# A change to a kernel

A Trainium2 kernel in raw Bass. Each change is traced through the code before it is run; then its result is given, and at the end why.

## The inputs

From the reference program:

~~~python
D_MODEL = 1024
BATCH = 1
SEQ = 1024
DEPTH = 1
MIX_WIDTH = D_MODEL
HEAD_GROUP_DIM = 64
MLA_HEADS = 8
MLA_NOPE_DIM = 64
MLA_ROPE_DIM = 32
MLA_V_DIM = HEAD_GROUP_DIM
MLA_Q_RANK = 256
MLA_KV_RANK = 128
ROPE_THETA = 10000.0
Q_BLOCK = 128
HYENA_CHANNELS = MIX_WIDTH - MLA_HEADS * MLA_V_DIM
HYENA_GROUPS = HYENA_CHANNELS // HEAD_GROUP_DIM
HYENA_ORDER = 2
SHORT_CONV = 3
FILTER_BANDS = 16
FILTER_EMB = 2 * FILTER_BANDS + 1
FILTER_HIDDEN = 64
DECAY_TARGET = 1e-2
FAST_DECAY_PCT = 0.3
SLOW_DECAY_PCT = 1.5
MAX_DECAY = math.log(DECAY_TARGET) / FAST_DECAY_PCT
MIN_DECAY = math.log(DECAY_TARGET) / SLOW_DECAY_PCT
N_GROUPS = MLA_HEADS + HYENA_GROUPS
IN_COLS = MLA_Q_RANK + MLA_KV_RANK + MLA_ROPE_DIM + (HYENA_ORDER + 1) * HYENA_CHANNELS
IN_SPLITS = (MLA_Q_RANK, MLA_Q_RANK + MLA_KV_RANK, MLA_Q_RANK + MLA_KV_RANK + MLA_ROPE_DIM)
FFN_HIDDEN = 2816
FFN_RES = 0.5
EPS = 1e-6
kernel_name = 'hymba_mla_hyena_macaron'
~~~

The reference program's inputs, by name, type and shape:

~~~text
x: float32 [1, 1024, 1024]
ffn1_norm_g: float32 [1, 1024]
ffn1_w_gate: float32 [1, 1024, 2816]
ffn1_w_up: float32 [1, 1024, 2816]
ffn1_w_down: float32 [1, 2816, 1024]
mix_norm_g: float32 [1, 1024]
w_in: float32 [1, 1024, 1952]
q_norm_g: float32 [1, 256]
w_uq: float32 [1, 256, 768]
kv_norm_g: float32 [1, 128]
w_ukv: float32 [1, 128, 1024]
hyena_conv_w: float32 [1, 3, 1536]
hyena_conv_b: float32 [1, 1536]
filt_w1: float32 [1, 33, 64]
filt_b1: float32 [1, 64]
filt_w2: float32 [1, 64, 64]
filt_b2: float32 [1, 64]
filt_w3: float32 [1, 64, 2048]
filt_freq: float32 [1, 64]
hyena_d: float32 [1, 2, 512]
head_norm_g: float32 [1, 1024]
w_out: float32 [1, 1024, 1024]
ffn2_norm_g: float32 [1, 1024]
ffn2_w_gate: float32 [1, 1024, 2816]
ffn2_w_up: float32 [1, 1024, 2816]
ffn2_w_down: float32 [1, 2816, 1024]
final_norm_g: float32 [1024]
~~~

## The kernel

This version passes the check below. Parts that the changes do not touch are left out, as marked.

~~~python
import math
from contextlib import ExitStack
import numpy as np
import concourse.bass as bass
import concourse.mybir as mybir
F32 = mybir.dt.float32
F32R = mybir.dt.float32r
ACT = mybir.ActivationFunctionType
ALU = mybir.AluOpType
AXX = mybir.AxisListType.X
P = 128
SEQ = 1024
D = 1024
KT = D // P
TT = SEQ // P
HALF = 512
FFN = 2816
EPS = 1e-6
Q_RANK, KV_RANK, ROPE = 256, 128, 32
HEADS, NOPE, VD = 8, 64, 64
QK = NOPE + ROPE
C = 512
HID = 64
# ... lines 24 to 28 left out
ds = bass.ds
# ... lines 30 to 34 left out
    hi = ((bits + 0x7FF + ((bits >> 12) & 1)) & 0xFFFFF000).astype(np.uint32).view(np.float32)
# ... lines 36 to 59 left out
    lo, hi = math.log(1e-2) / 1.5, math.log(1e-2) / 0.3
# ... lines 61 to 69 left out
class Chip:
    def __init__(self, nc, ctx):
        self.nc, self.sems = nc, []
        self.small_at = -(-nc.sbuf_base // 64) * 64
        self.small_end = self.small_at + 3072
        self.main = self.small_end
        self.ps = ctx.enter_context(nc.psum_tensor("ps", [P, 8 * HALF], F32))
    def at(self, name, kb, shape, dtype=F32):
        return self.nc.alloc_sbuf_tensor_at(name, shape, dtype, offset=self.main + int(kb * 1024))
# ... lines 79 to 86 left out
    def sem(self, name):
        self.sems.append(self.nc.alloc_semaphore(name=name))
        return self.sems[-1]
# ... lines 90 to 93 left out
    def bank(self, n, rows=P, cols=HALF):
        return self.ps[0:rows, n * HALF:n * HALF + cols]
    def pair(self, n, rows=P):
        return self.ps[0:rows, n * 2 * HALF:(n + 1) * 2 * HALF]
def three_pass(nc, outs, w_hi, w_lo, x_hi, x_lo, start, stop):
    for n, out in enumerate(outs):
        nc.tensor.matmul(out, w_hi, x_hi[n], start=start, stop=False)
        nc.tensor.matmul(out, w_hi, x_lo[n], start=False, stop=False)
    for n, out in enumerate(outs):
        last = nc.tensor.matmul(out, w_lo, x_hi[n], start=False, stop=stop)
    return last
def halves(x, k):
    return [x[:, k, 0:HALF], x[:, k, HALF:2 * HALF]]
class FeatureSplit:
    ADDED = KT - 2
    def __init__(self, chip, tag, src, gain, hi, lo, squares_kb, slots, root_kb, pair):
        self.nc, self.chip, self.src, self.gain, self.hi, self.lo, self.pair = chip.nc, chip, src, gain, hi, lo, pair
        self.slots = slots
        self.squares = chip.at(f"{tag}_squares", squares_kb, [P, slots, SEQ])
        self.rstd = chip.at(f"{tag}_rstd", root_kb, [P, SEQ])
        self.hi_ready, self.lo_ready = chip.sem(f"{tag}_hi_ready"), chip.sem(f"{tag}_lo_ready")
        self.squared, self.pair_added = chip.sem(f"{tag}_squared"), chip.sem(f"{tag}_pair_added")
        self.summed = chip.sem(f"{tag}_summed")
        self.rooted, self.rstd_ready = chip.sem(f"{tag}_rooted"), chip.sem(f"{tag}_rstd_ready")
    def scalar(self, act, k, src_ready, count):
        act.wait_ge(src_ready, count)
        self.round(act, k)
        self.square(act, k, src_ready, count)
    def round(self, act, k):
        self.nc.scalar.activation(self.hi[:, k, :], self.src[:, k, :], ACT.Copy,
                                  scale=self.gain[:, k:k + 1]).then_inc(self.hi_ready, 1)
    def square(self, act, k, src_ready, count):
        act.wait_ge(src_ready, count)
        if k >= self.slots:
            act.wait_ge(self.summed, (k - self.slots) // 2 + 1)
        self.nc.scalar.activation(self.squares[:, k % self.slots, :], self.src[:, k, :], ACT.Square).then_inc(self.squared, 1)
    def vector(self, dve, k):
        dve.wait_ge(self.hi_ready, k + 1)
        self.nc.vector.scalar_tensor_tensor(out=self.lo[:, k, :], in0=self.src[:, k, :], scalar=self.gain[:, k:k + 1],
                                            in1=self.hi[:, k, :].bitcast(F32), op0=ALU.mult,
                                            op1=ALU.subtract).then_inc(self.lo_ready, 1)
    def gpsimd(self, pool):
        for k in range(0, self.ADDED, 2):
            pool.wait_ge(self.squared, k + 2)
            a, b = self.squares[:, k % self.slots, :], self.squares[:, k % self.slots + 1, :]
            self.nc.gpsimd.tensor_tensor(a, a, b, ALU.add).then_inc(self.pair_added, 1)
    def tensor(self, pe, k):
        if k < self.ADDED:
            pe.wait_ge(self.pair_added, k // 2 + 1)
        else:
            pe.wait_ge(self.squared, k + 1)
        for n in range(2):
            last = self.nc.tensor.matmul(self.chip.bank(2 * self.pair + n), self.chip.ones[:, :],
                                         self.squares[:, k % self.slots, n * HALF:(n + 1) * HALF],
                                         start=(k == 0), stop=(k == KT - 1))
        last.then_inc(self.summed, 1)
    def root_of_mean(self, act):
        act.wait_ge(self.summed, KT // 2 + 1)
        self.nc.scalar.activation(self.rstd[:, :], self.chip.pair(self.pair), ACT.Sqrt, bias=self.chip.eps[:, 0:1],
                                  scale=1.0 / D).then_inc(self.rooted, 1)
    def invert(self, dve):
# ... lines 155 to 212 stand in the diff
    feat = chip.at("f_feat", 40, [EMB, SEQ])
    arg = chip.at("f_arg", 44, [HID, SEQ])
    turn = chip.at("f_turn", 48, [HID, SEQ])
    h1 = chip.at("f_h1", 52, [HID, SEQ])
# ... lines 217 to 236 left out
    hi_ready, lo_ready, absed, mag_ready, mag_summed = (s("f_hi_ready"), s("f_lo_ready"), s("f_absed"),
# ... lines 238 to 242 left out
    chip.spec_stored = spec_stored
# ... lines 244 to 262 left out
    with nc.Block() as block:
# ... lines 264 to 427 left out
        def _(dve):
# ... lines 429 to 448 left out
            for o in range(2):
                def mix(i, slot, o=o):
# ... lines 451 to 456 left out
                    done = nc.vector.tensor_tensor(mixd[slot][:, :, :], chip.pair(slot).rearrange("p (m c) -> p m c", m=2),
# ... lines 458 to 469 left out
                def low(i, slot, o=o):
                    dve.wait_ge(mixed, TT * o + i + 1)
                    dve.wait_ge(hi_ready, TT * o + i + 1)
                    nc.vector.tensor_tensor(at_tile(tap_lo, i), mixd[slot][:, :, :], at_tile(tap_hi, i).bitcast(F32),
                                            ALU.subtract).then_inc(lo_ready, 1)
# ... lines 475 to 521 left out
    def __init__(self, chip, tag, w_gate, w_up, w_down, xT, norm, kb):
        self.chip, self.nc, self.xT, self.norm = chip, chip.nc, xT, norm
        self.w_in = (w_gate, w_up)
        self.w_down = w_down
        self.wgu = [[[chip.at(f"{tag}_w{m}{s}{hl}", kb["wgu"] + 16 * s + 8 * m + 4 * hl, [P, KT, P], F32R) for hl in range(2)]
                     for m in range(2)] for s in range(2)]
        self.wd = [chip.at(f"{tag}_wd{hl}", kb["wd"] + 8 * hl, [P, 2, D], F32R) for hl in range(2)]
        self.gu_raw = [chip.at(f"{tag}_gu_raw{m}", kb["gu_raw"][m], [P, KT, 2 * P]) for m in range(2)]
        self.d_raw = chip.at(f"{tag}_d_raw", kb["d_raw"], [P, 2, D])
        self.h = [[chip.at(f"{tag}_h{g}{hl}", kb["h"] + 16 * g + 8 * hl, [P, 2, SEQ], F32R) for hl in range(2)]
                  for g in range(2)]
        self.h_whole = [chip.at(f"{tag}_h_whole{g}", kb["h"] + 16 * g + 8, [P, 2, SEQ]) for g in range(2)]
        self.gu_loaded, self.d_loaded = chip.sem(f"{tag}_gu_loaded"), chip.sem(f"{tag}_d_loaded")
        self.gu_hi, self.gu_ready = chip.sem(f"{tag}_gu_hi"), chip.sem(f"{tag}_gu_ready")
        self.d_hi, self.d_ready = chip.sem(f"{tag}_d_hi"), chip.sem(f"{tag}_d_ready")
        self.gate_done, self.up_done = chip.sem(f"{tag}_gate_done"), chip.sem(f"{tag}_up_done")
        self.gate_scaled, self.silu_done = chip.sem(f"{tag}_gate_scaled"), chip.sem(f"{tag}_silu_done")
        self.silu_scaled, self.h_made = chip.sem(f"{tag}_silu_scaled"), chip.sem(f"{tag}_h_made")
        self.h_hi, self.h_ready = chip.sem(f"{tag}_h_hi"), chip.sem(f"{tag}_h_ready")
        self.d_done, self.y_added = chip.sem(f"{tag}_d_done"), chip.sem(f"{tag}_y_added")
    def load_gu(self, sp, g, which=(0, 1)):
# ... lines 543 to 548 left out
    def round_gu(self, act, g, s, which=(0, 1)):
# ... lines 550 to 556 left out
    def rest_gu(self, dve, g, s, which=(0, 1)):
# ... lines 558 to 569 left out
    def run(self, split_here, after=None):
        nc, chip, STEPS, norm = self.nc, self.chip, self.STEPS, self.norm
# ... lines 572 to 759 left out
class ColumnWeights:
    def __init__(self, chip, tag, weights, raw_kb, split_kb):
        self.chip, self.nc, self.weights = chip, chip.nc, weights
        self.raw = [chip.at(f"{tag}_raw{s}", raw_kb + 4 * s, [P, KT, P]) for s in range(2)]
        self.split = [[chip.at(f"{tag}_split{s}{hl}", split_kb + 8 * s + 4 * hl, [P, KT, P], F32R) for hl in range(2)]
                      for s in range(2)]
        self.loaded = [chip.sem(f"{tag}_loaded{s}") for s in range(2)]
        self.hi, self.ready, self.used = chip.sem(f"{tag}_hi"), chip.sem(f"{tag}_ready"), chip.sem(f"{tag}_used")
    def load(self, sp, n, slot, col, cols=P):
        sp.dma_start(self.raw[slot][:, :, 0:cols],
                     self.weights.rearrange("(k p) c -> p k c", p=P)[:, :, ds(col, cols)]).then_inc(self.loaded[slot], 16)
    def round(self, act, n, slot, cols=P):
# ... lines 772 to 775 left out
    def rest(self, dve, n, slot, cols=P):
# ... lines 777 to 779 left out
    def product(self, pe, n, slot, outs, x_hi, x_lo, done, cols=P):
        pe.wait_ge(self.ready, n + 1)
        for k in range(KT):
            last = three_pass(self.nc, outs, self.split[slot][0][:, k, 0:cols], self.split[slot][1][:, k, 0:cols],
                              halves(x_hi, k), halves(x_lo, k), k == 0, k == KT - 1)
        last.then_inc(self.used, 1)
HEAD_TILES = 4
HY_TILES = 3 * C // P
class MixerInput:
    def __init__(self, norm, weights):
        self.norm, self.weights = norm, weights
def mixer_in_block(chip, xT, residual, w, norm, cq, ckv, kr, v_hi, v_lo, gates, conv_w, conv_b, hyena):
    nc = chip.nc
    x_hi, x_lo, rstd = norm.hi, norm.lo, norm.rstd
    spilled = chip.sem("m_spilled")
    padded = [chip.at(f"m_padded{s}", 144 + 4.25 * s, [P, SEQ + 2]) for s in range(2)]
    conv = [chip.at(f"m_conv{s}", 184 + 4 * s, [P, SEQ]) for s in range(2)]
# ... lines 797 to 802 stand in the diff
    def col(n):
        return n * P if n < 3 else Q_RANK + KV_RANK
    with nc.Block() as block:
        @block.sync
        def _(sp):
            sp.dma_start(residual, xT[:]).then_inc(spilled, 16)
            hyena.load_table(sp, 0)
            for n in range(2, HEAD_TILES):
                sp.wait_ge(w.ready, n - 1)
                w.load(sp, n, n % 2, col(n), ROPE if n == 3 else P)
# ... lines 813 to 818 left out
        def _(pe):
            for n in range(HEAD_TILES):
                cols = ROPE if n == 3 else P
                if n >= 2:
                    pe.wait_ge(evacuated, n - 1)
                elif n == 1:
                    pe.wait_ge(norm.rooted, 1)
                w.product(pe, n, n % 2, [chip.bank(2 * (n % 2), cols), chip.bank(2 * (n % 2) + 1, cols)],
                          x_hi, x_lo, None, cols)
            def product(j, slot):
                pe.wait_ge(evacuated, HY0 + j - 1)
                w.product(pe, HY0 + j, slot, [chip.bank(2 * slot), chip.bank(2 * slot + 1)], x_hi, x_lo, None)
            def turn(j, slot):
                pe.wait_ge(conv_step, 3 * (j + 1))
                if not isinstance(j, int) or j >= 2:
                    pe.wait_ge(settled, j - 1)
                for i in range(TT):
                    start = (i // 4) + 2 * P * (i % 4)
                    at = (2 + slot) * 2 * HALF + i * P
                    last = nc.tensor.transpose(chip.ps[:, at:at + P], conv[slot][:, start:start + 2 * P - 1:2],
# ... lines 839 to 847 stand in the diff
                product(j + 1, 1)
                turn(j, 0)
            turn(HY_TILES - 1, 1)
        @block.scalar
        def _(act):
# ... lines 853 to 858 stand in the diff
            def round_v(j, slot):
                act.wait_ge(turned, j + 1)
                nc.scalar.activation(v_hi[:, :, j * P:(j + 1) * P], chip.pair(2 + slot).rearrange("p (i c) -> p i c", i=TT),
# ... lines 862 to 867 stand in the diff
                w.round(act, HY0 + j + 1, 1)
                w.round(act, HY0 + j + 2, 0)
            w.round(act, N - 1, 1)
        @block.vector
        def _(dve):
# ... lines 873 to 875 left out
            norm.invert(dve)
            for n in range(HEAD_TILES):
# ... lines 878 to 880 left out
                if n == 3:
                    dve.wait_ge(kr_copied, 1)
                    nc.vector.tensor_tensor(kr[NOPE:QK, :], kr[NOPE:QK, :], rstd[NOPE:QK, :],
                                            ALU.mult).then_inc(evacuated, 1)
                else:
                    dst = (cq[:, 0, :], cq[:, 1, :], ckv[:, 0, :])[n]
# ... lines 887 to 907 left out
            def v_low(j, slot):
                dve.wait_ge(v_rounded, j + 1)
                nc.vector.tensor_tensor(v_lo[:, :, ds(j * P, P)], tokens(slot),
                                        v_hi[:, :, ds(j * P, P)].bitcast(F32), ALU.subtract).then_inc(settled, 1)
            def gate(j, slot, dst):
                dve.wait_ge(turned, j + 1)
                nc.vector.tensor_copy(dst, tokens(slot)).then_inc(settled, 1)
            def step(group, k, slot):
# ... lines 916 to 920 left out
                if group == 0:
                    v_low(j, slot)
                else:
# ... lines 924 to 931 stand in the diff
            for k in range(C // P):
                step(2, k, k % 2)
class Hyena:
# ... lines 935 to 939 left out
    def __init__(self, chip, dram):
        self.chip, self.nc, self.dram = chip, chip.nc, dram
        self.table = [chip.at(f"y_table{k}", kb, [P, TT // 2, 2, 2, P], F32R) for k, kb in enumerate((192, 144, 152))]
        self.table_loaded = [chip.sem(f"y_table_loaded{k}") for k in range(self.SLOTS)]
    def load_table(self, sp, n):
        kind, a, b = self.ORDER[n % self.UNITS]
        row = (a * (2 if kind == "f" else WT) + b) * P
        src = self.dram["fwd" if kind == "f" else "inv"]
        sp.dma_start(self.table[n % self.SLOTS][:].bitcast(F32), src[row:row + P, :]).then_inc(
            self.table_loaded[n % self.SLOTS], 16)
    def run(self, v_hi, v_lo, gates):
        chip, nc, dram, UNITS, STEPS = self.chip, self.nc, self.dram, self.UNITS, self.STEPS
# ... lines 952 to 1111 left out
def attention_block(chip, dram, cq, ckv, kr, attn):
    nc = chip.nc
    cq_hi, cq_lo = (chip.at(f"a_cq{h}", 8 * h, [P, 2, SEQ], F32R) for h in range(2))
    ckv_hi, ckv_lo = (chip.at(f"a_ckv{h}", 16 + 4 * h, [P, 1, SEQ], F32R) for h in range(2))
    v_all = chip.at("a_v_all", 24, [P, TT, HEADS * VD])
    v_head = [[chip.at(f"a_v{k}{h}", 40 + 4.5 * k + 2.25 * h, [P, TT, VD + 1], F32R) for h in range(2)] for k in range(2)]
    q_head = [[chip.at(f"a_q{k}{h}", 49 + 8 * k + 4 * h, [QK, SEQ], F32R) for h in range(2)] for k in range(2)]
    k_head = [[chip.at(f"a_k{k}{h}", 65 + 8 * k + 4 * h, [QK, SEQ], F32R) for h in range(2)] for k in range(2)]
    q_row = chip.at("a_q_row", 81, [QK, SEQ])
    swapped = chip.at("a_swapped", 85, [QK, SEQ])
    probs = [chip.at(f"a_probs{k}", 89 + 4 * k, [P, SEQ]) for k in range(2)]
    wq_raw = [chip.at(f"a_wq_raw{k}", 97 + 0.75 * k, [P, 2, QK]) for k in range(2)]
    wk_raw = [chip.at(f"a_wk_raw{k}", 98.5 + 0.25 * k, [P, NOPE]) for k in range(2)]
    wq = [[chip.at(f"a_wq{k}{h}", 99 + 1.5 * k + 0.75 * h, [P, 2, QK], F32R) for h in range(2)] for k in range(2)]
    wk = [[chip.at(f"a_wk{k}{h}", 102 + 0.5 * k + 0.25 * h, [P, NOPE], F32R) for h in range(2)] for k in range(2)]
    wv_raw = chip.at("a_wv_raw", 103, [P, HEADS * VD])
    wv = [chip.at(f"a_wv{h}", 105 + 2 * h, [P, HEADS * VD], F32R) for h in range(2)]
    out_t = [chip.at(f"a_out_t{k}", 109 + k, [VD + 1, 2 * P]) for k in range(2)]
# ... lines 1130 to 1144 stand in the diff
    q_out, k_out = s("a_q_out"), s("a_k_out")
    q_rowed, q_swapped, q_roped = s("a_q_rowed"), s("a_q_swapped"), s("a_q_roped")
    q_hi, q_ready, k_hi, k_ready, v_hi, v_ready = (s("a_q_hi"), s("a_q_ready"), s("a_k_hi"), s("a_k_ready"),
                                                   s("a_v_hi"), s("a_v_ready"))
# ... lines 1149 to 1153 left out
    R = slice(NOPE, QK)
    SCALE = QK ** -0.5
    T_Q, T_K = 1, 3
    def peeled(eng, step):
        step(0, 0)
        with by_two(eng, 1, HEADS - 1) as h:
            step(h, 1)
            step(h + 1, 0)
        step(HEADS - 1, 1)
    def is_last(h):
# ... lines 1164 to 1189 stand in the diff
                if not (isinstance(h, int) and h >= HEADS - 2):
                    sp.wait_ge(w_ready, 2 * (h + 1))
                    load(h + 2, slot)
                if not is_last(h):
# ... lines 1194 to 1196 left out
                step(h, 1)
                step(h + 1, 0)
            for h in range(HEADS - 3, HEADS):
# ... lines 1200 to 1216 stand in the diff
                    last = three_pass(nc, [chip.bank(2 * pair, QK), chip.bank(2 * pair + 1, QK)], wq[slot][0][:, k, :],
                                      wq[slot][1][:, k, :], halves(cq_hi, k), halves(cq_lo, k), k == 0, k == 1)
                last.then_inc(q_out, 1)
            def project_k(h, slot, pair):
                pe.wait_ge(w_ready, 2 * h + 2)
                three_pass(nc, [chip.bank(2 * pair, NOPE), chip.bank(2 * pair + 1, NOPE)], wk[slot][0][:, :],
                           wk[slot][1][:, :], halves(ckv_hi, 0), halves(ckv_lo, 0), True, True).then_inc(k_out, 1)
            def score(h, t, slot, pair):
                if is_first(h) and t == 0:
# ... lines 1226 to 1230 left out
                tok = slice(start, start + 2 * P - 1, 2)
# ... lines 1232 to 1235 left out
            def turn(h, t):
                g = TT * h + t
                pe.wait_ge(exped, g + 1)
                for half in range(2):
                    if not (is_first(h) and t == 0):
                        pe.wait_ge(pt_ready, 2 * g + half - 1)
                    for kt in range(4):
                        last = nc.tensor.transpose(chip.bank(4 + half)[:, kt * P:(kt + 1) * P],
                                                   probs[t % 2][:, (4 * half + kt) * P:(4 * half + kt + 1) * P],
                                                   chip.ident[:, :])
                    last.then_inc(turned, 1)
            def weigh(h, b, half, slot):
                blk = 4 * h + b
                if half == 0:
# ... lines 1250 to 1252 left out
                    if b == 0:
                        pe.wait_ge(v_ready, h + 1)
                    if not (is_first(h) and b < 2):
                        pe.wait_ge(out_stored, blk - 1)
                bank = chip.bank(6 + b % 2, VD + 1, 2 * P)
                for kt in range(4 * half, 4 * half + 4):
                    last = three_pass(nc, [bank], v_head[slot][0][:, kt, :], v_head[slot][1][:, kt, :],
# ... lines 1260 to 1262 left out
            def turn_out(h, b):
                pe.wait_ge(out_copied, 4 * h + b + 1)
                for u in range(2):
                    at = (6 + b % 2) * HALF + 2 * P + (VD + 2) * u
# ... lines 1267 to 1274 stand in the diff
                for t in range(TT):
                    last_head = is_last(h)
                    if t < TT - 1 or not last_head:
                        nxt = (h, t + 1, slot) if t < TT - 1 else (h + 1, 0, 1 - slot)
                        if t + 1 == 1:
                            if is_first(h):
# ... lines 1281 to 1283 left out
                        elif t == T_Q + 1 and not last_head:
# ... lines 1285 to 1308 left out
        def _(pool):
            for k in range(2):
                nc.gpsimd.memset(v_head[k][0][:, :, VD:VD + 1].bitcast(F32), 1.0).then_inc(ones_set, 1)
# ... lines 1312 to 1347 stand in the diff
                    act.wait_ge(k_out, h)
                nc.scalar.activation(wq[slot][0][:, :, :], wq_raw[slot][:, :, :], ACT.Copy).then_inc(w_hi, 1)
                nc.scalar.activation(wk[slot][0][:, :], wk_raw[slot][:, :], ACT.Copy).then_inc(w_hi, 1)
            def take_q(h, pair):
                act.wait_ge(q_out, h + 1)
                if not is_first(h):
                    act.wait_ge(q_ready, h)
                nc.scalar.activation(q_row[:, :], chip.pair(pair, QK), ACT.Copy, scale=SCALE).then_inc(q_rowed, 1)
            def round_k(h, slot, pair):
# ... lines 1357 to 1359 left out
                nc.scalar.activation(k_head[slot][0][0:NOPE, :], chip.pair(pair, NOPE), ACT.Copy).then_inc(k_hi, 1)
            def round_v(h, slot):
                if not (isinstance(h, int) and h < 2):
                    act.wait_ge(weighted, 4 * (h - 1))
                nc.scalar.activation(v_head[slot][0][:, :, 0:VD], v_all[:, :, ds(h * VD, VD)], ACT.Copy).then_inc(v_hi, 1)
# ... lines 1365 to 1367 left out
            def exponent(h, t):
# ... lines 1369 to 1373 left out
                nc.scalar.activation(probs[t % 2][:, :], chip.pair(pair), ACT.Exp,
                                     bias=chip.negmax[:, t % 2:t % 2 + 1]).then_inc(exped, 1)
            def round_pt(h, t):
# ... lines 1377 to 1380 left out
                for half in range(2):
                    act.wait_ge(turned, 2 * g + half + 1)
                    nc.scalar.activation(pt[b % 2][0][:, 4 * half:4 * half + 4, u * P:(u + 1) * P],
                                         chip.bank(4 + half).rearrange("p (k q) -> p k q", k=4), ACT.Copy).then_inc(pt_hi, 1)
            def copy_out(h, b):
                blk = 4 * h + b
                act.wait_ge(weighted, blk + 1)
                if not (is_first(h) and b < 2):
                    act.wait_ge(out_turned, blk - 1)
                nc.scalar.activation(out_t[b % 2][:, :], chip.bank(6 + b % 2, VD + 1, 2 * P), ACT.Copy).then_inc(out_copied, 1)
            def store_out(h, b):
                act.wait_ge(out_turned, 4 * h + b + 1)
                at = (6 + b % 2) * HALF + 2 * P
                src = chip.ps[:, at:at + 2 * (VD + 2)].rearrange("p (u d) -> p u d", u=2)[:, :, 0:VD + 1]
# ... lines 1395 to 1402 stand in the diff
            def step(h, slot):
                more = not is_last(h)
                for t in range(TT):
                    if more and t == T_Q:
                        take_q(h + 1, 0)
                    elif more and t == T_K:
# ... lines 1409 to 1422 left out
                    if more:
                        if t == 0:
                            round_w(h + 1, 1 - slot)
                        elif t == 4:
                            round_v(h + 1, 1 - slot)
                        elif t == 5:
                            round_q(h + 1, 1 - slot)
            peeled(act, step)
            copy_out(HEADS - 1, 3)
            store_out(HEADS - 1, 2)
# ... lines 1433 to 1440 stand in the diff
            dve.wait_ge(k_swapped, 32)
            nc.vector.tensor_tensor(kr[R, :], kr[R, :], cos_row[R, :], ALU.mult).then_inc(k_rope_step, 1)
            nc.vector.tensor_tensor(swapped[R, :], swapped[R, :], sin_row[R, :], ALU.mult).then_inc(k_rope_step, 1)
            dve.wait_ge(k_rope_step, 2)
            nc.vector.tensor_tensor(kr[R, :], kr[R, :], swapped[R, :], ALU.add).then_inc(k_rope_step, 1)
            dve.wait_ge(k_rope_step, 3)
            for k in range(2):
# ... lines 1448 to 1460 stand in the diff
                                        k_head[slot][0][0:NOPE, :].bitcast(F32), ALU.subtract).then_inc(k_ready, 1)
            def rest_q(h, slot):
                dve.wait_ge(q_hi, h + 1)
                nc.vector.tensor_tensor(q_head[slot][1][:, :], q_row[:, :], q_head[slot][0][:, :].bitcast(F32),
                                        ALU.subtract).then_inc(q_ready, 1)
            def row_max(h, t):
                g = TT * h + t
                c = slice(t % 2, t % 2 + 1)
                dve.wait_ge(scored, g + 1)
                if not (is_first(h) and t < 2):
# ... lines 1471 to 1473 left out
                nc.vector.tensor_scalar(chip.negmax[:, c], chip.rowmax[:, c], -1.0, None, ALU.mult).then_inc(negmax, 1)
            def rest_pt(h, t):
                g = TT * h + t
                b, u = t // 2, t % 2
                for half in range(2):
                    dve.wait_ge(pt_hi, 2 * g + half + 1)
# ... lines 1480 to 1487 stand in the diff
                more = not is_last(h)
                for t in range(TT):
                    if t < TT - 1:
                        row_max(h, t + 1)
                    elif more:
# ... lines 1493 to 1501 left out
def mixer_out_block(chip, dram, w, attn, hyena, xT, norm, ffn):
    nc = chip.nc
    CT = D // P
    mix_hi = chip.at("o_mix_hi", 32, [P, CT, SEQ], F32R)
    mix_lo = chip.at("o_mix_lo", 64, [P, CT, SEQ], F32R)
    squares = [chip.at(f"o_squares{k}", 128 + 4 * k, [P, TT, 2, VD]) for k in range(2)]
# ... lines 1508 to 1511 left out
    x_loaded, weight_squared, squared, power_ready, rooted = (s("o_x_loaded"), s("o_weight_squared"), s("o_squared"),
                                                              s("o_power_ready"), s("o_rooted"))
    summed, inverted, normed_ready = s("o_summed"), s("o_inverted"), s("o_normed_ready")
# ... lines 1515 to 1519 left out
    with nc.Block() as block:
# ... lines 1521 to 1534 left out
        def _(pe):
            def turn(ct):
                pe.wait_ge(normed_ready, ct + 1)
                for r in range(2):
                    n = 2 * ct + r
                    if n >= 4:
                        pe.wait_ge(mix_ready, n - 3)
                    for tt in range(TT // 2):
                        last = nc.tensor.transpose(chip.bank(4 + n % 4)[:, tt * P:(tt + 1) * P],
                                                   normed[ct % 2][:, r * (TT // 2) + tt, :, :].rearrange("p h d -> p (h d)"),
                                                   chip.ident[:, :])
                    last.then_inc(turned, 1)
# ... lines 1547 to 1565 left out
        def _(act):
            def square(ct):
                if ct >= 2:
                    act.wait_ge(power_ready, ct - 1)
                nc.scalar.activation(squares[ct % 2][:, :, :, :], heads(ct), ACT.Square).then_inc(squared, 1)
# ... lines 1571 to 1652 left out
    gain = chip.at("e_gain", 32, [P, D])
    junk = chip.at("e_junk", 36, [P, D])
    y = [chip.at(f"e_y{k}", 40 + 4 * k, [P, D]) for k in range(2)]
    total, root = chip.e_total, chip.e_root
    s = chip.sem
    gain_loaded, turned, squared, rooted, scaled = (s("e_gain_loaded"), s("e_turned"), s("e_squared"), s("e_rooted"),
                                                    s("e_scaled"))
    rstd_ready, stored = s("e_rstd_ready"), [s("e_stored0"), s("e_stored1")]
# ... lines 1661 to 1702 left out
        chip = Chip(nc, ctx)
        chip.ident = chip.small("ident", [P, P])
        chip.ones = chip.small("ones", [P, P])
        chip.eps = chip.small("eps", [P, 1])
        gains = {}
        for name, tiles in (("ffn1_norm_g", KT), ("mix_norm_g", KT), ("ffn2_norm_g", KT), ("q_norm_g", 2),
                            ("kv_norm_g", 1), ("head_norm_g", KT)):
            gains[name] = chip.small(f"g_{name}", [P, tiles])
        chip.q_gain, chip.kv_gain, chip.head_gain = gains["q_norm_g"], gains["kv_norm_g"], gains["head_norm_g"]
        conv_w = chip.small("conv_w", [P, 3, HY_TILES])
        conv_b = chip.small("conv_b", [P, HY_TILES])
        chip.fw1 = chip.at("f_w1", 204, [EMB, HID])
        chip.fw2 = chip.at("f_w2", 204.25, [HID, HID])
        chip.fcol = chip.small("fcol", [HID, 3])
        chip.negmax = chip.small("negmax", [P, 2])
        chip.rowmax = chip.small("rowmax", [P, 2])
        chip.o_power = chip.small("o_power", [P, KT, 2 * TT])
        chip.o_rstd = chip.at("o_rstd", 201, [P, KT, 2 * TT])
        chip.o_weight2 = chip.at("o_weight2", 202, [P, TT, HEADS])
        chip.e_total = chip.small("e_total", [P, TT])
        chip.e_root = chip.small("e_root", [P, TT])
        chip.consts_ready = chip.sem("consts_ready")
# ... lines 1725 to 1747 left out
        cq = chip.at("cq", 128, [P, 2, SEQ])
        ckv = chip.at("ckv", 136, [P, 1, SEQ])
        kr = chip.at("kr", 140, [QK, SEQ])
# ... lines 1751 to 1771 left out
def kernel(**inputs):
# ... lines 1773 to 1775 left out
    arrays, dram = {}, {}
    for name in INPUTS:
# ... lines 1778 to 1782 left out
        dram[name] = nc.dram_tensor(f"in_{name}", a.shape, F32, kind="ExternalInput").ap()
    out = nc.dram_tensor("out_y", (SEQ, D), F32, kind="ExternalOutput")
    dram["out"] = out.ap()
    dram["residual"] = nc.dram_tensor("residual", (P, KT * SEQ), F32, kind="Internal").ap()
    dram["spectra"] = nc.dram_tensor("spectra", (2 * WT * P, 4 * C), F32, kind="Internal").ap()
# ... lines 1788 to 1790 left out
        dram[name] = nc.inline_tensor(a, name=f"c_{name}").ap()
# ... lines 1792 to 1794 left out
~~~

## The check

Each version is built for the chip and then run in the instruction-level simulator with its race detector on. The run must end, and the outputs must be finite and agree with the reference within bounds. A version can fail by a data race, a semaphore race, a deadlock, NaN or inf, wrong values, a read of memory that it has not written, or a refusal by the build. The simulator fills memory that was never written with NaN and refuses most reads of bytes that still belong to an earlier tile.

## Change 1, to the kernel above

~~~diff
--- before.py
+++ after.py
@@ -155,58 +155,35 @@
         dve.wait_ge(self.rooted, 1)
         self.nc.vector.reciprocal(self.rstd[:, :], self.rstd[:, :]).then_inc(self.rstd_ready, 1)
         dve.wait_ge(self.rstd_ready, 1)
-class FeatureNorm:
-    def __init__(self, chip, tag, src, tiles, gain, hi, lo, squares, root, scaled, pair=0):
+class LatentNorm:
+    def __init__(self, chip, tag, src, tiles, gain, squares, root, pair):
         self.nc, self.chip, self.src, self.tiles, self.gain = chip.nc, chip, src, tiles, gain
-        self.hi, self.lo, self.squares, self.root, self.scaled, self.pair = hi, lo, squares, root, scaled, pair
-        self.squared = chip.sem(f"{tag}_squared")
-        self.summed = chip.sem(f"{tag}_summed")
-        self.rooted = chip.sem(f"{tag}_rooted")
-        self.rstd_ready = chip.sem(f"{tag}_rstd_ready")
-        self.y_scaled = chip.sem(f"{tag}_y_scaled")
-        self.hi_ready = chip.sem(f"{tag}_hi_ready")
-        self.lo_ready = chip.sem(f"{tag}_lo_ready")
-    def scalar(self, act, src_ready=None):
-        nc = self.nc
-        for k in range(self.tiles):
-            if src_ready is not None:
-                act.wait_ge(src_ready, k + 1)
-            if k >= 2:
-                act.wait_ge(self.summed, k - 1)
-            nc.scalar.activation(self.squares[:, k % 2, :], self.src[:, k, :], ACT.Square).then_inc(self.squared, 1)
-        act.wait_ge(self.summed, self.tiles)
-        nc.scalar.activation(self.root[:, :], self.chip.pair(self.pair), ACT.Sqrt, bias=self.chip.eps[:, 0:1],
-                             scale=1.0 / (self.tiles * P)).then_inc(self.rooted, 1)
-        for k in range(self.tiles):
-            act.wait_ge(self.y_scaled, k + 1)
-            nc.scalar.activation(self.hi[:, k, :], self.scaled[:, k % 2, :], ACT.Copy).then_inc(self.hi_ready, 1)
-    def tensor(self, pe):
-        nc = self.nc
+        self.squares, self.root, self.pair = squares, root, pair
+        self.squared, self.summed, self.rooted = (chip.sem(f"{tag}_squared"), chip.sem(f"{tag}_summed"),
+                                                  chip.sem(f"{tag}_rooted"))
+        self.inverted, self.scaled = chip.sem(f"{tag}_inverted"), chip.sem(f"{tag}_scaled")
+    def square(self, act, k):
+        self.nc.scalar.activation(self.squares[:, k, :], self.src[:, k, :], ACT.Square).then_inc(self.squared, 1)
+    def sum(self, pe):
         for k in range(self.tiles):
             pe.wait_ge(self.squared, k + 1)
             for n in range(2):
-                last = nc.tensor.matmul(self.chip.bank(2 * self.pair + n), self.chip.ones[:, :],
-                                        self.squares[:, k % 2, n * HALF:(n + 1) * HALF],
-                                        start=(k == 0), stop=(k == self.tiles - 1))
-            last.then_inc(self.summed, 1)
-    def vector(self, dve):
-        nc = self.nc
+                last = self.nc.tensor.matmul(self.chip.bank(2 * self.pair + n), self.chip.ones[:, :],
+                                             self.squares[:, k, n * HALF:(n + 1) * HALF],
+                                             start=(k == 0), stop=(k == self.tiles - 1))
+        last.then_inc(self.summed, 1)
+    def root_of_mean(self, act):
+        act.wait_ge(self.summed, 1)
+        self.nc.scalar.activation(self.root[:, :], self.chip.pair(self.pair), ACT.Sqrt, bias=self.chip.eps[:, 0:1],
+                                  scale=1.0 / (self.tiles * P)).then_inc(self.rooted, 1)
+    def invert(self, dve):
         dve.wait_ge(self.rooted, 1)
-        nc.vector.reciprocal(self.root[:, :], self.root[:, :]).then_inc(self.rstd_ready, 1)
-        dve.wait_ge(self.rstd_ready, 1)
-        def low(k):
-            dve.wait_ge(self.hi_ready, k + 1)
-            nc.vector.tensor_tensor(self.lo[:, k, :], self.scaled[:, k % 2, :], self.hi[:, k, :].bitcast(F32),
-                                    ALU.subtract).then_inc(self.lo_ready, 1)
+        self.nc.vector.reciprocal(self.root[:, :], self.root[:, :]).then_inc(self.inverted, 1)
+    def scale(self, dve):
+        dve.wait_ge(self.inverted, 1)
         for k in range(self.tiles):
-            if k >= 2:
-                dve.wait_ge(self.lo_ready, k - 1)
-            nc.vector.scalar_tensor_tensor(out=self.scaled[:, k % 2, :], in0=self.src[:, k, :],
-                                           scalar=self.gain[:, k:k + 1], in1=self.root[:, :],
-                                           op0=ALU.mult, op1=ALU.mult).then_inc(self.y_scaled, 1)
-            if k >= 1:
-                low(k - 1)
-        low(self.tiles - 1)
+            self.nc.vector.scalar_tensor_tensor(out=self.src[:, k, :], in0=self.src[:, k, :], scalar=self.gain[:, k:k + 1],
+                                                in1=self.root[:, :], op0=ALU.mult, op1=ALU.mult).then_inc(self.scaled, 1)
 def filters_block(chip, dram, xT, norm, ffn, columns):
     nc = chip.nc
     x_in = [chip.at(f"x_in{k}", kb, [P, D]) for k, kb in enumerate((32, 36, 56, 60))]
@@ -797,6 +774,10 @@
     s = chip.sem
     evacuated, pads, conv_step = s("m_evacuated"), s("m_pads"), s("m_conv_step")
     kr_copied = s("m_kr_copied")
+    latent_squares = chip.at("m_latent_squares", 112, [P, 2, SEQ])
+    q_norm = LatentNorm(chip, "mq", cq, Q_RANK // P, chip.q_gain, latent_squares, chip.at("m_q_root", 120, [P, SEQ]), 2)
+    kv_norm = LatentNorm(chip, "mkv", ckv, KV_RANK // P, chip.kv_gain, latent_squares,
+                         chip.at("m_kv_root", 124, [P, SEQ]), 3)
     turned, v_rounded, settled = s("m_turned"), s("m_v_rounded"), s("m_settled")
     HY0 = HEAD_TILES
     N = HEAD_TILES + HY_TILES
@@ -839,9 +820,16 @@
                                                chip.ident[:, :])
                 last.then_inc(turned, 1)
             product(0, 0)
-            for j in range(1, 4):
-                product(j, j % 2)
-                turn(j - 1, (j - 1) % 2)
+            q_norm.sum(pe)
+            product(1, 1)
+            kv_norm.sum(pe)
+            pe.wait_ge(q_norm.rooted, 1)
+            turn(0, 0)
+            product(2, 0)
+            pe.wait_ge(kv_norm.rooted, 1)
+            turn(1, 1)
+            product(3, 1)
+            turn(2, 0)
             with by_two(pe, 4, HY_TILES) as j:
                 product(j, 0)
                 turn(j - 1, 1)
@@ -853,6 +841,9 @@
             norm.root_of_mean(act)
             for n in range(1, HEAD_TILES):
                 w.round(act, n + 1, (n + 1) % 2, ROPE if n + 1 == 3 else P)
+                if n >= 2:
+                    act.wait_ge(evacuated, n - 1)
+                    q_norm.square(act, n - 2)
             act.wait_ge(w.used, HEAD_TILES)
             nc.scalar.activation(kr[NOPE:QK, :], chip.pair(1, ROPE), ACT.Copy).then_inc(kr_copied, 1)
             act.wait_ge(spilled, 16)
@@ -862,6 +853,11 @@
                                      ACT.Copy).then_inc(v_rounded, 1)
             for j in range(C // P + 2):
                 w.round(act, HY0 + j + 1, 1 - j % 2)
+                if j == 0:
+                    q_norm.root_of_mean(act)
+                    kv_norm.square(act, 0)
+                elif j == 1:
+                    kv_norm.root_of_mean(act)
                 if 1 <= j <= C // P:
                     round_v(j - 1, (j - 1) % 2)
             with by_two(act, C // P + 2, HY_TILES - 2) as j:
@@ -924,8 +920,10 @@
                     gate(j, slot, gates[group - 1][:, :, ds(k * P, P)])
             w.rest(dve, HY0 + 1, 1)
             convolve(0, 0)
+            latents = (q_norm.invert, q_norm.scale, kv_norm.invert, kv_norm.scale)
             for k in range(C // P):
                 step(0, k, k % 2)
+                latents[k](dve)
             with by_two(dve, 0, C // P) as k:
                 step(1, k, 0)
                 step(1, k + 1, 1)
@@ -1130,15 +1128,10 @@
     pt = [[chip.at(f"a_pt{k}{h}", 144 + 16 * k + 8 * h, [P, TT, 2 * P], F32R) for h in range(2)] for k in range(2)]
     cos_row = chip.at("a_cos_row", 176, [QK, SEQ])
     sin_row = chip.at("a_sin_row", 180, [QK, SEQ])
-    squares, root, scaled = (chip.at("a_squares", 144, [P, 2, SEQ]), chip.at("a_root", 152, [P, SEQ]),
-                             chip.at("a_scaled", 156, [P, 2, SEQ]))
-    squares2, root2, scaled2 = (chip.at("a_squares2", 164, [P, 2, SEQ]), chip.at("a_root2", 172, [P, SEQ]),
-                                chip.at("a_scaled2", 89, [P, 2, SEQ]))
-    q_norm = FeatureNorm(chip, "aq", cq, Q_RANK // P, chip.q_gain, cq_hi, cq_lo, squares, root, scaled, 0)
-    kv_norm = FeatureNorm(chip, "akv", ckv, KV_RANK // P, chip.kv_gain, ckv_hi, ckv_lo, squares2, root2, scaled2, 1)
     s = chip.sem
     ropes_loaded, wv_loaded, k_swapped = s("a_ropes_loaded"), s("a_wv_loaded"), s("a_k_swapped")
     w_loaded = [s(f"a_w_loaded{k}") for k in range(2)]
+    latent_hi, latent_ready = s("a_latent_hi"), s("a_latent_ready")
     wv_hi, wv_ready, v_out, v_stored = s("a_wv_hi"), s("a_wv_ready"), s("a_v_out"), s("a_v_stored")
     k_rope_step, rope_hi, rope_ready, ones_set = (s("a_k_rope_step"), s("a_rope_hi"), s("a_rope_ready"), s("a_ones_set"))
     w_hi, w_ready = s("a_w_hi"), s("a_w_ready")
@@ -1164,26 +1157,35 @@
         return isinstance(h, int) and h == HEADS - 1
     def is_first(h):
         return isinstance(h, int) and h == 0
+    latents = [((cq_hi[:, k, :], cq_lo[:, k, :]), cq[:, k, :]) for k in range(2)]
+    latents.append(((ckv_hi[:, 0, :], ckv_lo[:, 0, :]), ckv[:, 0, :]))
+    def rotate_q(eng, ops, h):
+        eng.wait_ge(q_swapped, 32 * (h + 1))
+        ops.tensor_tensor(q_row[R, :], q_row[R, :], cos_row[R, :], ALU.mult).then_inc(q_roped, 1)
+        eng.wait_ge(q_roped, 3 * h + 1)
+        ops.tensor_tensor(swapped[R, :], swapped[R, :], sin_row[R, :], ALU.mult).then_inc(q_roped, 1)
+        eng.wait_ge(q_roped, 3 * h + 2)
+        ops.tensor_tensor(q_row[R, :], q_row[R, :], swapped[R, :], ALU.add).then_inc(q_roped, 1)
     with nc.Block() as block:
         @block.sync
         def _(sp):
+            def load(h, slot):
+                sp.dma_start(wq_raw[slot][:], dram["w_uq"].rearrange("(k p) c -> p k c", p=P)[:, :, ds(h * QK, QK)]
+                             ).then_inc(w_loaded[slot], 16)
+                sp.dma_start(wk_raw[slot][:], dram["w_ukv"][:, ds(h * 2 * VD, NOPE)]).then_inc(w_loaded[slot], 16)
+            load(0, 0)
             sp.dma_start(swapped[NOPE:NOPE + 16, :], kr[NOPE + 16:QK, :]).then_inc(k_swapped, 16)
             sp.dma_start(swapped[NOPE + 16:QK, :], kr[NOPE:NOPE + 16, :]).then_inc(k_swapped, 16)
             sp.dma_start(cos_row[R, :], dram["rope"][0:ROPE, :]).then_inc(ropes_loaded, 16)
             sp.dma_start(sin_row[R, :], dram["rope"][ROPE:2 * ROPE, :]).then_inc(ropes_loaded, 16)
             w_ukv = dram["w_ukv"].rearrange("k (h t d) -> k h t d", h=HEADS, t=2)
             sp.dma_start(wv_raw[:, :].rearrange("p (h d) -> p h d", h=HEADS), w_ukv[:, :, 1, :]).then_inc(wv_loaded, 16)
-            def load(h, slot):
-                sp.dma_start(wq_raw[slot][:], dram["w_uq"].rearrange("(k p) c -> p k c", p=P)[:, :, ds(h * QK, QK)]
-                             ).then_inc(w_loaded[slot], 16)
-                sp.dma_start(wk_raw[slot][:], dram["w_ukv"][:, ds(h * 2 * VD, NOPE)]).then_inc(w_loaded[slot], 16)
             def swap(h):
                 sp.wait_ge(q_rowed, h + 1)
                 if is_first(h):
                     sp.wait_ge(k_rope_step, 3)
                 sp.dma_start(swapped[NOPE:NOPE + 16, :], q_row[NOPE + 16:QK, :]).then_inc(q_swapped, 16)
                 sp.dma_start(swapped[NOPE + 16:QK, :], q_row[NOPE:NOPE + 16, :]).then_inc(q_swapped, 16)
-            load(0, 0)
             load(1, 1)
             swap(0)
             def step(h, slot):
@@ -1200,17 +1202,14 @@
                 step(h, h % 2)
         @block.tensor
         def _(pe):
-            q_norm.tensor(pe)
-            kv_norm.tensor(pe)
-            pe.wait_ge(wv_ready, 1)
-            pe.wait_ge(kv_norm.lo_ready, 1)
-            for i in range(TT):
-                if i >= 4:
-                    pe.wait_ge(v_stored, i - 3)
-                tok = slice(i * P, (i + 1) * P)
-                three_pass(nc, [chip.bank(4 + i % 4)], ckv_hi[:, 0, tok], ckv_lo[:, 0, tok], [wv[0][:, :]], [wv[1][:, :]],
-                           True, True).then_inc(v_out, 1)
-            pe.wait_ge(q_norm.lo_ready, 2)
+            def project_v():
+                pe.wait_ge(wv_ready, 1)
+                for i in range(TT):
+                    if i >= 4:
+                        pe.wait_ge(v_stored, i - 3)
+                    tok = slice(i * P, (i + 1) * P)
+                    three_pass(nc, [chip.bank(4 + i % 4)], ckv_hi[:, 0, tok], ckv_lo[:, 0, tok], [wv[0][:, :]],
+                               [wv[1][:, :]], True, True).then_inc(v_out, 1)
             def project_q(h, slot, pair):
                 pe.wait_ge(w_ready, 2 * h + 1)
                 for k in range(2):
@@ -1267,8 +1266,11 @@
                     last = nc.tensor.transpose(chip.ps[:, at:at + VD + 1], out_t[b % 2][:, u * P:(u + 1) * P],
                                                chip.ident[0:VD + 1, 0:VD + 1])
                 last.then_inc(out_turned, 1)
+            pe.wait_ge(latent_ready, 2)
             project_q(0, 0, 1)
+            pe.wait_ge(latent_ready, 3)
             project_k(0, 0, 0)
+            project_v()
             pe.wait_ge(q_rowed, 1)
             score(0, 0, 0, 1)
             def step(h, slot):
@@ -1312,36 +1314,21 @@
                 nc.gpsimd.memset(v_head[k][1][:, :, VD:VD + 1].bitcast(F32), 0.0).then_inc(ones_set, 1)
             pool.wait_ge(ones_set, 4)
             pool.wait_ge(ropes_loaded, 32)
-            def rotate_q(h):
-                if not is_first(h):
-                    pool.wait_ge(v_ready, h)
-                pool.wait_ge(q_swapped, 32 * (h + 1))
-                nc.gpsimd.tensor_tensor(q_row[R, :], q_row[R, :], cos_row[R, :], ALU.mult).then_inc(q_roped, 1)
-                pool.wait_ge(q_roped, 3 * h + 1)
-                nc.gpsimd.tensor_tensor(swapped[R, :], swapped[R, :], sin_row[R, :], ALU.mult).then_inc(q_roped, 1)
-                pool.wait_ge(q_roped, 3 * h + 2)
-                nc.gpsimd.tensor_tensor(q_row[R, :], q_row[R, :], swapped[R, :], ALU.add).then_inc(q_roped, 1)
             def rest_v(h, slot):
                 pool.wait_ge(q_roped, 3 * h + 3)
                 pool.wait_ge(v_hi, h + 1)
                 nc.gpsimd.tensor_tensor(v_head[slot][1][:, :, 0:VD], v_all[:, :, ds(h * VD, VD)],
                                         v_head[slot][0][:, :, 0:VD].bitcast(F32), ALU.subtract).then_inc(v_ready, 1)
             def step(h, slot):
-                rotate_q(h)
+                if not is_first(h):
+                    pool.wait_ge(v_ready, h)
+                    rotate_q(pool, nc.gpsimd, h)
                 rest_v(h, slot)
             peeled(pool, step)
         @block.scalar
         def _(act):
-            q_norm.scalar(act)
-            kv_norm.scalar(act)
-            act.wait_ge(wv_loaded, 16)
-            nc.scalar.activation(wv[0][:, :], wv_raw[:, :], ACT.Copy).then_inc(wv_hi, 1)
-            act.wait_ge(k_rope_step, 3)
-            for k in range(2):
-                nc.scalar.activation(k_head[k][0][R, :], kr[R, :], ACT.Copy).then_inc(rope_hi, 1)
-            for i in range(TT):
-                act.wait_ge(v_out, i + 1)
-                nc.scalar.activation(v_all[:, i, :], chip.bank(4 + i % 4), ACT.Copy).then_inc(v_stored, 1)
+            for dst, src in latents:
+                nc.scalar.activation(dst[0], src, ACT.Copy).then_inc(latent_hi, 1)
             def round_w(h, slot):
                 act.wait_ge(w_loaded[slot], 16 * (h - slot) + 32)
                 if not is_first(h):
@@ -1395,8 +1382,17 @@
                 dst = attn[:, 2 * b:2 * b + 2, ds(h, 1), 0:VD + 1].rearrange("p u h d -> p u (h d)")
                 nc.scalar.activation(dst, src, ACT.Copy).then_inc(out_stored, 1)
             round_w(0, 0)
+            act.wait_ge(wv_loaded, 16)
+            nc.scalar.activation(wv[0][:, :], wv_raw[:, :], ACT.Copy).then_inc(wv_hi, 1)
             take_q(0, 1)
             round_k(0, 0, 0)
+            act.wait_ge(k_rope_step, 3)
+            for k in range(2):
+                nc.scalar.activation(k_head[k][0][R, :], kr[R, :], ACT.Copy).then_inc(rope_hi, 1)
+            for i in range(TT):
+                act.wait_ge(v_out, i + 1)
+                nc.scalar.activation(v_all[:, i, :], chip.bank(4 + i % 4), ACT.Copy).then_inc(v_stored, 1)
+            act.wait_ge(v_stored, TT)
             round_v(0, 0)
             round_q(0, 0)
             exponent(0, 0)
@@ -1433,8 +1429,17 @@
             store_out(HEADS - 1, 3)
         @block.vector
         def _(dve):
-            q_norm.vector(dve)
-            kv_norm.vector(dve)
+            for n, (dst, src) in enumerate(latents):
+                dve.wait_ge(latent_hi, n + 1)
+                nc.vector.tensor_tensor(dst[1], src, dst[0].bitcast(F32), ALU.subtract).then_inc(latent_ready, 1)
+            def rest_w(h, slot):
+                dve.wait_ge(w_hi, 2 * h + 1)
+                nc.vector.tensor_tensor(wq[slot][1][:, :, :], wq_raw[slot][:, :, :], wq[slot][0][:, :, :].bitcast(F32),
+                                        ALU.subtract).then_inc(w_ready, 1)
+                dve.wait_ge(w_hi, 2 * h + 2)
+                nc.vector.tensor_tensor(wk[slot][1][:, :], wk_raw[slot][:, :], wk[slot][0][:, :].bitcast(F32),
+                                        ALU.subtract).then_inc(w_ready, 1)
+            rest_w(0, 0)
             dve.wait_ge(wv_hi, 1)
             nc.vector.tensor_tensor(wv[1][:, :], wv_raw[:, :], wv[0][:, :].bitcast(F32), ALU.subtract).then_inc(wv_ready, 1)
             dve.wait_ge(ropes_loaded, 32)
@@ -1448,13 +1453,6 @@
                 dve.wait_ge(rope_hi, k + 1)
                 nc.vector.tensor_tensor(k_head[k][1][R, :], kr[R, :], k_head[k][0][R, :].bitcast(F32),
                                         ALU.subtract).then_inc(rope_ready, 1)
-            def rest_w(h, slot):
-                dve.wait_ge(w_hi, 2 * h + 1)
-                nc.vector.tensor_tensor(wq[slot][1][:, :, :], wq_raw[slot][:, :, :], wq[slot][0][:, :, :].bitcast(F32),
-                                        ALU.subtract).then_inc(w_ready, 1)
-                dve.wait_ge(w_hi, 2 * h + 2)
-                nc.vector.tensor_tensor(wk[slot][1][:, :], wk_raw[slot][:, :], wk[slot][0][:, :].bitcast(F32),
-                                        ALU.subtract).then_inc(w_ready, 1)
             def rest_k(h, slot, pair):
                 dve.wait_ge(k_hi, h + 1)
                 nc.vector.tensor_tensor(k_head[slot][1][0:NOPE, :], chip.pair(pair, NOPE),
@@ -1480,8 +1478,8 @@
                     view = [pt[b % 2][k][:, 4 * half:4 * half + 4, u * P:(u + 1) * P] for k in range(2)]
                     nc.vector.tensor_tensor(view[1], chip.bank(4 + half).rearrange("p (k q) -> p k q", k=4),
                                             view[0].bitcast(F32), ALU.subtract).then_inc(pt_ready, 1)
-            rest_w(0, 0)
             rest_k(0, 0, 0)
+            rotate_q(dve, nc.vector, 0)
             rest_q(0, 0)
             row_max(0, 0)
             def step(h, slot):
~~~

### Trace

1. Hunks in order.
   - `FeatureNorm` becomes `LatentNorm`: in-place scale of `src`, own semaphores, `summed` incremented once.
   - Mixer allocations: `m_latent_squares` 112–120, `m_q_root` 120–124, `m_kv_root` 124–128; pairs 2 and 3 (banks 4,5 and 6,7).
   - Mixer tensor: two `sum` calls, two `rooted` waits, unrolled j=1..3.
   - Mixer scalar: `square` at n=2,3; `root_of_mean` and `kv_norm.square` at j=0; kv root at j=1.
   - Mixer vector: `latents[k]` after each `step(0, k, ...)`.
   - Attention: norm buffers removed, `latent_hi`/`latent_ready` added, shared `rotate_q`, `load(0, 0)` moved first, `project_v` moved after head 0's q and k, scalar prologue reordered, head 0's rotation moved from gpsimd to vector, `rest_w(0, 0)` moved up.

2. Do the q squares read written `cq`? At n=2 scalar waits `evacuated` ≥ 1 and squares tile 0. At n=3 it waits ≥ 2 and squares tile 1. The vector loop writes `cq[:, 0]`, `cq[:, 1]`, `ckv[:, 0]` in the order n=0,1,2, and tensor's own `wait_ge(evacuated, n - 1)` shows one increment per tile. The two squares go to different slots of `latent_squares`, so nothing is reused. Closed.

3. Can the new scalar waits block? At n=2, `w.round(3)` is already issued. Evacuation 1 needs product 0 and at most splits whose high halves scalar has issued by then. At n=3, `w.round(4)` is issued before `evacuated` ≥ 2. Evacuation 2 needs product 1, whose wait in tensor's own loop is `norm.rooted`, issued before the loop. No cycle from printed lines; the bodies of `round` and `rest` are left out.

4. Does `kv_norm.square(act, 0)` lack a wait for `ckv`? It follows `q_norm.root_of_mean`, which waits `summed` ≥ 1. Tensor reaches `q_norm.sum` only after `product(0, 0)`, which waits `evacuated` ≥ 3, and the third evacuation is `ckv`. The chain orders the read. It also overwrites slot 0 of `latent_squares`. The q sum's matmuls read slots 0 and 1, and only the last one increments. The Trainium skill (TensorE page) says matmuls complete in program order, so slot 0 is free. Closed by the `summed` wait.

5. PSUM. The q sum writes banks 4,5 after `product(0, 0)` on banks 0,1. `turn(0, 0)` is the next writer of 4,5, behind `pe.wait_ge(q_norm.rooted, 1)`. The kv sum writes 6,7, and `turn(1, 1)` follows `pe.wait_ge(kv_norm.rooted, 1)`. `start=(k == 0)` opens each bank; for kv, tiles=1 gives start and stop together. The main norm's pair is evidently freed by `norm.rooted` before n=1 uses banks 2,3. The order product 1, turn 0, product 2, turn 1, product 3, turn 2 equals the old loop. No two engines share a bank without waits between their accesses.

6. Deadlock around j=0,1. Scalar j=0 rounds tile 5, then waits the q sum: product 0 needs tile 4's split, rounded at n=3, and `squared` 2, already issued. Scalar j=1 rounds tile 6, then waits the kv sum: tensor needs `product(1, 1)`, whose split is vector's `w.rest(dve, HY0 + 1, 1)` before `convolve(0, 0)`, and `evacuated` ≥ 4. That last evacuation needs `kr_copied`, incremented before the j loop. `kv_norm.squared` was issued at j=0. Then `round_v(0, 0)` needs `turn(0, 0)`: q root at j=0 and `conv_step` 3. Vector's `v_low(0)` needs `v_rounded` 1, following the kv root, which does not depend on that `v_low`. For j=2, `turn(1, 1)` needs the kv root, already passed. No cycle.

7. Vector latents: k=0 inverts q, k=1 scales q tiles 0 and 1, k=2 inverts kv, k=3 scales kv. `invert` waits `rooted`; `scale` waits `inverted`, so no same-engine read after write is bare. The in-place write of `cq` follows scalar's square reads through `rooted`, and vector's evacuation writes are ordered by the same chain through `squared`. Operands are full 128 partitions in SBUF plus a [P,1] gain: legal. The gains' load is left out.

8. Bytes 112–128: does anything live there in the mixer? The placements of `gates`, `v_hi`, `norm.hi` and `norm.rstd` are left out. Gates, if placed there, get their first write in `step(1, ...)` at the earliest, after `latents[3]` and vector's own later waits in `convolve`, and scalar and tensor accesses are finished through `rooted`. `rstd` is unseen. Printed mixer buffers (128–144 latents, 144–152.5 `padded`, 184–192 `conv`, table 192) do not overlap. This is the residual risk.

9. Attention start. Scalar copies three latents to F32R hi tiles; vector waits `latent_hi` n+1 and increments `latent_ready` to 3. Tensor waits 2 before `project_q`, 3 before `project_k`. `ckv_hi` for `project_v` is covered by that 3. Scalar then runs `round_w(0, 0)` (loads 32 on slot 0), vector `rest_w(0, 0)` gives `w_ready` 2, and both projections run. `wv_hi` then gives `wv_ready`. `take_q` and `round_k` need only `q_out` and `k_out`. `k_rope_step` 3 comes from vector without needing scalar beyond `wv_hi`, already issued. `rope_hi` then serves vector's loop. `project_v` needs `wv_ready` and `v_stored`, both supplied. `v_stored` ≥ 8 orders `v_all` before `round_v`.

10. PSUM in attention at head 0: q in banks 2,3, k in 0,1, v in 4–7. `score(0, 0, 0, 1)` overwrites 2,3 behind `q_rowed`. The first `turn` writes banks 4,5 after `exped` 1, and `exponent(0, 0)` follows scalar's `wait_ge(v_stored, TT)`. Score's remaining first-tile waits are left out and unchanged.

11. Is `q_roped` a semaphore race, with vector incrementing for h=0 and gpsimd for h≥1? Vector raises it to 1, 2, 3, waiting for 1 and 2 in between. Gpsimd's `rest_v(0)` waits `q_roped` ≥ 3 before anything of head 1, so its first increment makes 4. In a middle trip, h=3, it waits 10 and 11; last, h=7, 22 and 23 with final 24. Values never mix. Closed by `pool.wait_ge(q_roped, 3 * h + 3)`.

12. Vector's rotation: `ropes_loaded` 32 is waited earlier; `q_swapped` 32 needs `q_rowed` 1 and `k_rope_step` 3, both issued before vector reaches it. All operands lie on partitions 64–95. `rest_q` waits `q_hi`, which needs scalar's `round_q`. That sits behind `round_v`, which gpsimd does not gate for head 0. Head 1's `take_q` waits `q_ready` 1, so `q_row` and then `swapped` are overwritten only after vector finished. No cycle and no unordered overwrite.

13. Weighing: no fault found on the printed lines. The riskiest new accesses are the `ckv` square, closed by `summed` through `evacuated` ≥ 3, and the shared `q_roped`, closed by `rest_v`'s wait. What remains open is the unseen placement around 112–128. The forecast is a pass.

Verdict before the run: it passes the check (chance of passing: 82 in 100).

### Result

The version passed the check.

## Why change 1 passed

A near version failed with a data race:

~~~text
RaceCondition: Single-core race (core 0)
READ(a_v_all_6045) without proper synchronization with prior op WRITE(a_v_all_6045) which is Activation instruction #267, but this READ is only synchronized with Activation instructions through #266.
Prior Instruction I-7615 : ACT Activation wait:S[a_v_out]>=5 out=[dt.float32@a_v_all_6045_set+2048:[[4096, 128], [1, 512]]] in=[dt.float32@ps_set+2048:[[4096, 128], [1, 512]], 0, 1, 0] func=ActivationFunctionType.Copy  update:S[a_v_stored]++1
[cut]
~~~

From that version to this one:

~~~diff
--- before.py
+++ after.py
@@ -1393,4 +1393,5 @@
                 act.wait_ge(v_out, i + 1)
                 nc.scalar.activation(v_all[:, i, :], chip.bank(4 + i % 4), ACT.Copy).then_inc(v_stored, 1)
+            act.wait_ge(v_stored, TT)
             round_v(0, 0)
             round_q(0, 0)
~~~

The easiest place to break was `v_all` at the start of the attention block. Scalar writes it in eight copies and then reads it itself in `round_v(0, 0)`. Issue order on that queue does not order the read behind the writes.

In the kernel before the change, `round_w(0, 0)` came after the copies. Its `w_hi` led through `w_ready` and `q_out` back to scalar's wait in `take_q(0, 1)`, before `round_v`. The change puts both ahead of the copies, so `act.wait_ge(v_stored, TT)` takes over.

The near version lacks only that line. Its message names the write with `wait:S[a_v_out]>=5` at offset 2048. That is i = 4, since 4 × 512 = 2048, and it is instruction #267. The read was synchronized only through #266, the copy for i = 3. The count fits: tensor's last wait in `project_v` is `v_stored` ≥ 7 - 3 = 4, which scalar inherits through `v_out` ≥ 8. Copies 4 to 7 stay uncovered. The message does not name the reader; it is likely the activation in `round_v(0, 0)`.

The deciding rule, that scalar's issue order alone does not synchronize a same-engine read with the write, comes from the message. The Trainium skill's VectorE page supports it with stale same-engine reads measured on trn2, including a ScalarE accumulator output used as the next `scale`. This exact pair on a chip: not run.

The trace in hindsight. Step 9 decided it: "`v_stored` ≥ 8 orders `v_all` before `round_v`". That is the line the near version lacks. The step gave it one clause and did not say what had protected the read before, and step 13 ranked the `ckv` square and `q_roped` as riskier instead.



Steps 3, 8, 10 and 12 leaned on left-out bodies or placements, and step 5 assumed that the main norm's pair was free. The pass settles, for the simulator, the doubt over bytes 112 to 128 and the unseen waits.

To carry over. When a prologue is reordered, look at each buffer that one engine both writes and reads, and check that a wait on the last write's own semaphore, a round trip begun after that write, or an explicit drain still stands before the read. A wait that covers only an earlier write of a loop, such as `v_stored` ≥ 4 of 8, does not protect the rest.
